# A change to a kernel

A Trainium2 kernel in raw Bass. Each change is traced through the code before it is run; then its result is given, and at the end why.

## The inputs

From the reference program:

~~~python
D_MODEL = 1024
BATCH = 1
SEQ = 256
DEPTH = 2
N_META = 16
BLK = 128
PAD = BLK - N_META
ROPE_THETA = 10000.0
EPS = 1e-6
NEG = -1e30
FOX_HEADS = 8
FOX_DH = 64
MLA_HEADS = 8
MLA_NOPE = 64
MLA_ROPE = 32
MLA_V = 64
MLA_QLORA = 384
MLA_KVLORA = 256
SWA_HEADS = 8
SWA_KV_HEADS = 2
SWA_DH = 64
WINDOW = 128
BRANCH_W = 512
N_BRANCH = 3
SPLIT_SIZES = (
    FOX_HEADS * FOX_DH, FOX_HEADS * FOX_DH, FOX_HEADS * FOX_DH, FOX_HEADS, BRANCH_W,
    MLA_QLORA, MLA_KVLORA, MLA_ROPE, BRANCH_W,
    SWA_HEADS * SWA_DH, SWA_KV_HEADS * SWA_DH, SWA_KV_HEADS * SWA_DH, BRANCH_W,
    N_BRANCH * D_MODEL,
)
N_IN = sum(SPLIT_SIZES)
MIX_W = D_MODEL // 4
N_BRANCH_2 = 4
CHUNK = 64
ROPE_BASE = 10000.0
CONV_K = 4
RET_HEADS = 4
RET_DK = MIX_W // RET_HEADS
RET_DV = MIX_W // RET_HEADS
SSD_HEADS = 4
SSD_P = MIX_W // SSD_HEADS
SSD_N = 128
SSD_GROUPS = 2
SSD_CONV_CH = MIX_W + 2 * SSD_GROUPS * SSD_N
GLA_HEADS = 4
GLA_DK = MIX_W // (2 * GLA_HEADS)
GLA_DV = MIX_W // GLA_HEADS
def setup_inputs(seed=0):
    out = dict(first_inputs(seed))
    for name, value in second_inputs(seed + 1).items():
        if name != "x":
            out[name + "_2"] = value
    return out
def setup_inputs(seed=0):
    import zlib
    import numpy as np
    out = dict(_drawn_inputs(seed))
    spreads = {}
    factors = {'norm_g': 3.106,
     'g_cq': 8.0,
     'g_ckv': 6.299,
     'sinks': 5.607,
     'ret_norm_g_2': 20.437,
     'ssd_conv_b_2': 3.099,
     'ssd_norm_g_2': 11.948,
     'gla_b_alpha_2': 3.5,
     'gla_norm_g_2': 21.0,
     'ml_conv_b_2': 7.532,
     'ml_b_i_2': 64.0,
     'ml_norm_g_2': 22.315,
     'final_norm_g_2': 7.742,
     'ffn_norm_g_2': 6.651}
    for name, (base, spread) in spreads.items():
        noise = np.random.default_rng([zlib.crc32(name.encode()), seed]).standard_normal(out[name].shape)
        drawn = base * np.exp(spread * noise) if base else spread * noise
        out[name] = jnp.asarray(drawn.astype(out[name].dtype))
    for name, factor in factors.items():
        out[name] = (out[name] * factor).astype(out[name].dtype)
    return out
~~~

## The kernel

This version passes the check below. Parts that the changes do not touch are left out, as marked.

~~~python
from contextlib import ExitStack
import numpy as np
import concourse.bass as bass
from concourse import mybir
F32 = mybir.dt.float32
F32R = mybir.dt.float32r
U32 = mybir.dt.uint32
ALU = mybir.AluOpType
ACT = mybir.ActivationFunctionType
AX = mybir.AxisListType
P = 128
D = 1024
KT = D // P
DEPTH = 2
META = 16
# ... lines 16 to 27 left out
LV = [64, 32, 16, 8, 4, 2, 1]
FF = 2816
EXPERTS = 8
NF = FF // P
CAP = 104
# ... lines 33 to 38 stand in the diff
TILES = 3 * UPS
def constants():
    f = np.float32
    cols, parts = {}, []
    def put(name, a):
        full = np.zeros((P, a.shape[1]), f)
        full[:a.shape[0]] = a
        at = sum(x.shape[1] for x in parts)
# ... lines 47 to 76 left out
    first = sum(x.shape[1] for x in parts)
# ... lines 78 to 84 left out
    put("iota", np.tile(np.arange(1, CAP + 1, dtype=f), (P, 1)))
    put("first", np.tile(np.arange(8, 0, -1, dtype=f), (P, 1)))
# ... lines 87 to 92 left out
def build(nc, a, consts, out, events):
    ccols, _, c_shared, c_first = constants()
    with ExitStack() as ctx:
# ... lines 96 to 120 left out
        def carve(*shape):
            n = int(np.prod(shape))
            top[0] += n
            first = top[0] - n
# ... lines 125 to 150 left out
        sq = carve(KT, TA)
        rstd = carve(2, TA)
        eps = carve(4)
# ... lines 154 to 157 left out
        stat = carve(2, 16)
        mark = top[0] = -(-top[0] // 8) * 8
        def const(name, parts=P):
            at, n = ccols[name]
            if at < c_shared:
                return cs[0:parts, at:at + n]
            if at < c_first:
                return cs1[0:parts, at - c_shared:at - c_shared + n]
            return cs2[0:parts, at - c_first:at - c_first + n]
# ... lines 167 to 186 left out
        T = SEQ
# ... lines 188 to 197 left out
        par2 = carve(620)
# ... lines 199 to 217 left out
        for place in (at_xbc, upper):
# ... lines 219 to 226 left out
        ytok = sq.rearrange("p a b -> p (a b)")[:, 0:2 * D].rearrange("p (t d) -> p t d", t=2)
        x2, h2 = x[:, :, META:TA], h[:, :, 0:T]
# ... lines 229 to 246 left out
        raw, raw_r = map(list, zip(*[carve_both(2048) for _ in range(6)]))
        top[0] = mark
        hi_f, hi_r = zip(*[high_places(2048) for _ in range(HI)])
# ... lines 250 to 262 left out
        act_f, act_h = high_places(2, 2 * CAP)
        act_l = high_places(2, 2 * CAP)[1]
        act_e = carve(2, 2 * P)
        gt_r = high_places(T)[1]
        pall_f, pall_r = zip(*[high_places(2, CAP) for _ in range(2)])
        htok_f, htok_h = high_places(2, D)
        htok_l = high_places(2, D)[1]
        route = carve(18, 16)
# ... lines 271 to 277 left out
        passes = route[:, 17, 0:1].bitcast(mybir.dt.int32)
        banks = [ctx.enter_context(nc.psum_tensor(f"bank{i}", [P, 512], F32)) for i in range(8)]
        ACC = banks[0:2]
        SB = banks[2:4]
        TB = banks[4:6]
        XB = banks[6]
        OB = banks[7]
        sems, counts = {}, {}
        value_of = [None]
        def family(name):
            if name not in sems:
                sems[name] = ctx.enter_context(nc.semaphore(name))
                counts[name] = 0
            return sems[name]
        def sig(name, *key, by=1):
            s = family(name)
            counts[name] += by
            new[(name, *key)] = counts[name]
            value_of[0] = s, counts[name]
            return s, by
        def at(name, *key):
            return family(name), events.get((name, *key), 1)
        w_loaded = [family(f"w_loaded{i}") for i in range(NSLOT)]
        block = ctx.enter_context(nc.Block())
        unit = {}
# ... lines 303 to 313 left out
        def full(eng, *name):
            n = unit[name]
            eng.wait_ge(*at(f"acc_full{n % 2}", *name))
            return ACC[n % 2]
        def free(*name):
            n = unit[name]
            s = family(f"acc_free{n % 2}")
            value_of[0] = s, n // 2 + 1
            return s, 1
        def evacuated(*name):
            n = unit[name]
            return family(f"acc_free{n % 2}"), n // 2 + 1
# ... lines 326 to 332 left out
            def settle(self):
                if self.last:
                    self.eng.wait_ge(*self.last)
        pcol, pcol2, param_dmas = {}, {}, []
# ... lines 337 to 339 left out
        def pc(name, i=0, parts=P, at_=0):
            c, par_ = (pcol1[name][0] + i, par1) if name in pcol1 else (pcol2[name][0] + i, par2)
            return par_[at_:at_ + parts, c:c + 1]
# ... lines 343 to 402 left out
        R = [r for l in range(DEPTH) for r in ropes(l)] + [r for l in range(DEPTH) for r in ropes2(l)]
# ... lines 404 to 407 left out
        NORM_SETS = (range(0, 3), range(3, 7))
# ... lines 409 to 465 left out
        YB = [*SB, *TB]
# ... lines 467 to 478 left out
        def mlp(pe, l, total):
            def down(c):
                f0, nf = STEPS[c]
                for F in range(f0, f0 + nf):
# ... lines 483 to 486 left out
                    for j in range(KT):
                        for i, (w_, a_) in enumerate(((high, a_h), (low, a_h), (high, a_l))):
                            ins = pe.matmul(YB[j // 2][:, (j % 2) * T:(j % 2 + 1) * T], w_[:, j * P:(j + 1) * P], a_,
                                            start=(F == 0 and j % 2 == 0 and i == 0), stop=(F == NF - 1 and i == 2),
                                            skip_group_check=True)
                    ins.then_inc(*sig("down_done", F))
            for c, (f0, nf) in enumerate(STEPS):
                for f in range(nf):
# ... lines 495 to 506 left out
                    order = [(m, k, i) for m in range(2) for k in range(KT) for i in range(3)]
                    if F == 0:
                        order = [(m, k, i) for m in range(2) for k in range(KT) for i in (0, 2)] + \
                            [(m, k, 1) for m in range(2) for k in range(KT)]
                    for m, k, i in order:
# ... lines 512 to 514 left out
                        w_, h_, event = ((high, src[0], "h_high"), (high, src[1], "h_ready"), (low, src[0], None))[i]
# ... lines 516 to 526 left out
        def transposes(pe, g):
# ... lines 528 to 532 left out
            p, bank, side = sm[g % 2], TB[g % 2], XB[0:META, 2 * P * (g % 2):2 * P * (g % 2 + 1)]
# ... lines 534 to 569 left out
        def up_tile(g, half):
            return 2 * g + half if g < 2 else 4 + 3 * (g - 2) + half
        def down_tile(d):
            return 3 * d + 6 if d < UPS - 2 else TILES - UPS + d
        def turns(eng, body):
            eng.wait_ge(*at("passes_known"))
            n = eng.value_load(passes[0:1, :], min_val=1, max_val=PASSES)
            with eng.Fori(0, n) as p:
                body(p)
            return n
        def tile_done(p, n):
# ... lines 581 to 617 stand in the diff
                                            start=(t == 0 and part is htok_h), stop=(t == 1 and part is htok_l))
# ... lines 619 to 624 stand in the diff
                                           picked[0:CAP, (4 * j + k) * P:(4 * j + k + 1) * P], const("ident", CAP)[:, 0:CAP])
                    if j:
                        for t in range(2):
                            ins = pe.matmul(OB[0:CAP, 4 * CAP:4 * CAP + 1], pall_f[e % 2][:, t, :],
                                            route[:, 5, 8 * t + e:8 * t + e + 1], start=(t == 0), stop=(t == 1))
                    ins.then_inc(family("m_gathered"), 1)
            def slot_turn(p, e):
                pe.wait_ge(family("m_he"), p * 2 * EXPERTS + min(2 * e + 4, 2 * EXPERTS))
                for t in range(2):
                    ins = pe.transpose(XB[0:CAP, t * P:(t + 1) * P], pall_f[e % 2][:, t, :], const("ident"))
                ins.then_inc(family("m_gt_full"), 1)
            def up(p, g):
# ... lines 637 to 641 left out
                for half in range(2):
# ... lines 643 to 649 left out
                    ins.then_inc(family("m_done"), 1)
            def turn(p, g):
                pe.wait_ge(family("m_hidden"), p * UPS + g + 1)
# ... lines 653 to 656 left out
            def down(p, d):
                e, c = divmod(d, HALF)
                n = down_tile(d)
                pe.wait_ge(family("m_split"), p * TILES + n + 1)
# ... lines 661 to 678 stand in the diff
                    for part in (ye_h, ye_l):
# ... lines 680 to 685 stand in the diff
                for g in range(UPS + 2):
                    e, c = divmod(g, HALF)
                    if g < UPS:
                        up(p, g)
# ... lines 690 to 695 left out
                    if c == 8 and e + 1 < EXPERTS:
                        if e:
                            pe.wait_ge(family("m_added"), p * 4 * EXPERTS + 4 * e)
                        gather(p, e + 1)
                    if c == 9 and e + 1 < EXPERTS:
# ... lines 701 to 726 stand in the diff
            act.wait_ge(*at("top_diff"))
            A(route[:, 7, 0:2], route[:, 6, 0:2], ACT.Exp).then_inc(*sig("top_exp"))
            def high(p, n):
                act.wait_ge(family(f"m_raw{n % RAW}"), p * (16 * TILES // RAW) + 16 * (n // RAW + 1))
                act.wait_ge(*tile_done(p, n - HI))
                cp(hi_r[n % HI], raw[n % RAW]).then_inc(family("m_high"), 1)
            def he_high(p, e, j):
                act.wait_ge(family("m_gathered"), p * 2 * EXPERTS + 2 * e + j + 1)
                cp(he_h[e % 2][:, 4 * j:4 * j + 4, :], (XB, OB)[j][:, 0:4 * CAP].rearrange("p (k c) -> p k c", k=4))\
                    .then_inc(family("m_he_high"), 1)
            def picked_out(p, e):
                for j in range(2):
                    act.wait_ge(family("m_picked"), p * 2 * EXPERTS + 2 * e + j + 1)
                    cp(picked[0:CAP, 512 * j:512 * j + 512], (XB, OB)[j][0:CAP, :]).then_inc(family("m_picked_out"), 1)
            def expert_in(p, e):
                he_high(p, e, 0)
                he_high(p, e, 1)
# ... lines 744 to 751 stand in the diff
                    e, c = divmod(s, HALF)
                    if c == 3 and e:
                        y_high(p, e - 1)
                    if s < UPS:
# ... lines 756 to 760 left out
                    if s == UPS:
                        high(p, down_tile(UPS - 2))
                        high(p, down_tile(UPS - 1))
                    if 1 <= s <= UPS:
# ... lines 765 to 773 stand in the diff
                        expert_in(p, e + 1)
# ... lines 775 to 783 stand in the diff
            S3, TS, TTn = V.scalar_tensor_tensor, V.tensor_scalar, V.tensor_tensor
            def both(i):
                return route[:, i, :].rearrange("p (t e) -> p t e", t=2)
            lt, eq, oh1, oh2, sel, gate, pos = both(0), both(1), both(2), both(3), both(4), both(5), both(8)
# ... lines 788 to 824 stand in the diff
            st(V.reciprocal(route[:, 13, 0:2], route[:, 12, 0:2]))
            st.settle()
            st(TTn(route[:, 14, 0:2], route[:, 13, 0:2], route[:, 7, 0:2], ALU.mult))
            st.settle()
# ... lines 829 to 845 stand in the diff
                TTn(raw_r[n % RAW], raw[n % RAW], hi_f[n % HI], ALU.subtract).then_inc(family("m_split"), 1)
            def he_low(p, e, j):
                dve.wait_ge(family("m_he_high"), p * 2 * EXPERTS + 2 * e + j + 1)
                if j:
# ... lines 850 to 861 stand in the diff
                    dve.wait_ge(family("m_y_high"), p * 2 * EXPERTS + 2 * e + j + 1)
                    TTn(ye_l[0:CAP, part], SB[j][0:CAP, :], ye_f[0:CAP, part], ALU.subtract).then_inc(family("m_y_low"), 1)
            def add(p, e, r):
# ... lines 865 to 872 stand in the diff
                        y_low(p, e - 1)
                    if s < UPS:
                        low(p, up_tile(s, 0))
                        if s == 0:
# ... lines 877 to 882 left out
                    if 1 <= s <= UPS:
                        g = s - 1
                        dve.wait_ge(family("m_tanh"), p * UPS + g + 1)
                        S3(out=hid[2 + g % 2][0:CAP, 0:T], in0=hid[g % 2][0:CAP, 0:T], scalar=1.0,
                           in1=ACC[g % 2][0:CAP, 0:T], op0=ALU.add, op1=ALU.mult).then_inc(family("m_silu"), 1)
                        dve.wait_ge(family("m_silu"), p * UPS + g + 1)
                        S3(out=act_e[0:CAP, g % 2, :], in0=hid[2 + g % 2][0:CAP, 0:T],
                           scalar=slot_gate[0:CAP, g // HALF % 2:g // HALF % 2 + 1], in1=ACC[g % 2][0:CAP, T:2 * T], op0=ALU.mult, op1=ALU.mult).then_inc(family("m_hidden"), 1)
                    if s >= 2:
                        dve.wait_ge(family("m_act_high"), p * UPS + s - 1)
# ... lines 893 to 896 left out
                    if 4 <= c < 8 and e:
                        add(p, e - 1, c - 4)
                    if c == 4 and e + 1 < EXPERTS:
                        place(p, e + 1)
# ... lines 901 to 915 stand in the diff
                n = unit[name] = len(unit)
                if n >= 2:
# ... lines 918 to 923 stand in the diff
                    ins = pe.matmul(out(bank), lhsT, rhs, start=(i == 0), stop=(i == len(mms) - 1))
                ins.then_inc(*sig(f"acc_full{unit[name] % 2}", *name))
                if chunk is not None:
                    last_use[chunk] = (f"acc_full{unit[name] % 2}", *name)
# ... lines 928 to 935 left out
            def split_pieces(src, kt, c, cuts):
                n, first = len(chunks), len(tiles)
# ... lines 938 to 943 left out
            def gemm3(name, ch, c0, m, operands, out, slots=tuple(range(KT)), key=None, src=(hh, hl), half=None):
                n, first, high, low = ch
# ... lines 946 to 949 left out
                bank = ACC[unit[name] % 2] if half else open_group(name)
                kinds = ((high, src[0], "h_high"), (high, src[1], "h_ready"), (low, src[0], None))
                kt = range(len(slots))
                order = [(k, i) for k in kt for i in range(3)]
                if key is not None:
                    order = [(k, i) for k in kt for i in (0, 2)] + [(k, 1) for k in kt]
                for k, i in order:
                    w_, h_, event = kinds[i]
# ... lines 958 to 970 left out
            def gemm3_two(names, ch, cols, m, lo, n, key, src=(hh, hl), between=None):
                first, high, low = ch[1:]
                tile = max(i for i in range(first, len(tiles)) if tiles[i][1] < cols[1] + m)
                two = [open_group(name) for name in names]
                kinds = ((high, src[0], "h_high"), (low, src[0], None), (high, src[1], "h_ready"))
                for part in ((0, 1), (2,)):
                    if part == (2,) and between:
                        between()
                    for name, bank, c0 in zip(names, two, cols):
# ... lines 980 to 983 left out
                        for k in range(KT):
                            for i in part:
                                w_, h_, event = kinds[i]
# ... lines 987 to 999 left out
            def total(bank, key, acc, n):
# ... lines 1001 to 1010 left out
            for j in range(KT):
                bank = open_group(("xt", j))
# ... lines 1013 to 1147 left out
            for l in range(DEPTH):
# ... lines 1149 to 1208 left out
                bank = open_group(("rt", l))
# ... lines 1210 to 1213 left out
                for t in range(2):
                    bank = open_group(("sxt", l, t))
# ... lines 1216 to 1240 left out
                for n in range(4):
                    for j in range(KT):
# ... lines 1243 to 1246 left out
                        gemm3(("br2", l, n, j // 2), ch, j % 4 * P, P, lambda w_, h_: (w_, h_[:, 0:T]),
                              lambda b: b[:, j % 2 * T:(j % 2 + 1) * T], slots=(0, 1), src=y2_places[n][1:],
                              key=None if j else ("branch2", l, n), half=j % 2)
                        if n < 2 and j % 4 in GATED:
                            gate_units(1)
                for j in range(KT):
# ... lines 1253 to 1282 stand in the diff
                if n >= NSLOT:
                    sp.wait_ge(*at(*last_use[n - NSLOT]))
                for o, k, c, src in chunks[n]:
                    sp.dma_start(wring[n % NSLOT][:, o:o + k * c].rearrange("p (k c) -> p k c", k=k), src)\
                        .then_inc(*sig(f"w_loaded{n % NSLOT}", n, by=16))
            def mlp_step(c):
                f0, nf = STEPS[c]
                if c >= 3:
                    sp.wait_ge(*at("down_done", sum(STEPS[c - 3]) - 1))
                lo, hi = f0 * P, (f0 + nf) * P
                for m, w in enumerate((a["ffn_w1_2"], a["ffn_w3_2"])):
                    sp.dma_start(mring[c % 3][:, 2048 * m:2048 * m + KT * nf * P].rearrange("p (k c) -> p k c", k=KT),
                                 w[0][:, lo:hi].rearrange("(k p) c -> p k c", p=P)).then_inc(*sig(f"mlp_w13_{c % 3}", c, by=16))
# ... lines 1296 to 1306 left out
            for n in range(mid):
# ... lines 1308 to 1313 left out
                if n >= params2_from[0]:
                    for dst, src in later[:6]:
                        sp.dma_start(dst, src, allow_slow_non_contiguous=True)\
                            .then_inc(*sig("mix_gains" if len(later) == len(param_dmas) - n1 else "params2", by=16))
                        later = later[1:]
            assert not later
            sp.wait_ge(*at("mix_done", 0))
            for c in range(12):
                if c == 2:
                    sp.wait_ge(*at("up1", 1))
                    for i in range(2):
                        sp.wait_ge(*at("raw_moved", i))
                mlp_step(c)
            for n in range(mid, len(chunks)):
# ... lines 1328 to 1339 stand in the diff
            pl = Steps(pool, "pool_own")
            pl(pool.memset(eps[:, 0:1], EPS))
            pl.settle()
            pl(pool.memset(eps[:, 1:2], EPS * EPS))
# ... lines 1344 to 1374 left out
        def _(act):
            A, cp = nc.scalar.activation, nc.scalar.copy
# ... lines 1377 to 1381 left out
            def freed_by(i):
                s_, _, _ = tiles[i]
# ... lines 1384 to 1387 left out
            def high_parts(until, done=None):
                while high_no[0] < until and (done is None or freed_by(high_no[0]) <= done):
                    i = high_no[0]
                    high_no[0] += 1
                    s_, c0, c1 = tiles[i]
                    n, kt, c, first = splits[s_]
# ... lines 1394 to 1438 left out
                        raw_tile(("raw", l), raw1, "norm_g0", x, k, TA)
# ... lines 1440 to 1606 left out
            for l in range(DEPTH):
# ... lines 1608 to 1768 left out
                if l == 0:
# ... lines 1770 to 1777 left out
                    for F in range(NF):
# ... lines 1779 to 1783 left out
                        act_high(F)
                        if F + 1 < NF:
                            down_high(F + 1)
                        if F >= NF - 2:
# ... lines 1788 to 1805 stand in the diff
            st = Steps(dve, "dve_own")
            for b in TB:
                st(V.memset(b[0:P, 0:META], 0.0))
            dve.wait_ge(*at("memory_set"))
# ... lines 1810 to 1854 left out
            def low_until(until):
                while low_no[0] < until:
                    i = low_no[0]
                    low_no[0] += 1
                    s_, c0, c1 = tiles[i]
# ... lines 1860 to 1934 left out
                st(V.tensor_tensor_scan(tsc[0:8, 2, :], const("ones", 8)[:, 0:1].broadcast_to((8, TA)),
                                        tsc[0:8, 3, :], 0.0, ALU.mult, ALU.add))
# ... lines 1937 to 2133 left out
                st(V.tensor_tensor_scan(dst, const("ones")[n0:n1_, 0:1].broadcast_to((n1_ - n0, T)), src, 0.0,
                                        ALU.mult, op))
# ... lines 2136 to 2158 left out
            for l in range(DEPTH):
# ... lines 2160 to 2376 left out
                for n in range(4):
                    for j in range(KT // 2):
# ... lines 2379 to 2382 left out
                        two = slice(2 * j, 2 * j + 2)
# ... lines 2384 to 2419 left out
                if l == 0:
# ... lines 2421 to 2447 left out
                    dve.wait_ge(*at("down_done", NF - 1))
                    st(V.tensor_copy(stat[0:1, 0, 14:15], stat[0:1, 0, 13:14]), sig("ffn_done"))
                    for j in range(KT):
                        st(TTn(x2[:, j, :], YB[j // 2][:, (j % 2) * T:(j % 2 + 1) * T], x2[:, j, :], ALU.add),
# ... lines 2452 to 2469 stand in the diff
    from concourse.bass_utils import run_bass_kernel_spmd
    arrays = {name: np.ascontiguousarray(v) for name, v in inputs.items()}
    arrays["consts"] = constants()[1]
    w1, w3, w2 = (arrays.pop(f"moe_w{i}_2")[0] for i in (1, 3, 2))
    moe = np.empty((EXPERTS, HALF, 3, P, 2048), np.float32)
# ... lines 2475 to 2491 left out
~~~

## The check

Each version is built for the chip and then run in the instruction-level simulator with its race detector on. The run must end, and the outputs must be finite and agree with the reference within bounds. A version can fail by a data race, a semaphore race, a deadlock, NaN or inf, wrong values, a read of memory that it has not written, or a refusal by the build. The simulator fills memory that was never written with NaN and refuses most reads of bytes that still belong to an earlier tile.

## Change 1, to the kernel above

~~~diff
--- before.py
+++ after.py
@@ -33,6 +33,7 @@
 PASSES = -(-SEQ // CAP)
 W2B = 384
 RAW = 8
+AHEAD_MOE = 6
 HI = 4
 HALF = NF // 2
 UPS = EXPERTS * HALF
@@ -581,37 +582,39 @@
             return family("m_done"), p * TILES + n + 1 + RAW
         def gained(k):
             return (asc, tsc)[k // 4][:, k % 4, 0:T]
-        token_root, token_scale = route[:, 17, 8:10], route[:, 17, 10:12]
-        def moe_pe(pe, gemm, open_group):
-            two = [open_group(("logit", t)) for t in range(2)]
-            for k in range(KT):
-                pe.wait_ge(*at("gained", k))
-                c = pcol2["router"][0] + 8 * k
+        token_root, token_scale, token_sum = route[:, 17, 8:10], route[:, 17, 10:12], route[:, 17, 12:14]
+        flat_h = h.rearrange("p a b -> p (a b)")
+        gain_row, square_out = flat_h[:, 0:D], [flat_h[:, D + i * T:D + (i + 1) * T] for i in range(4)]
+        def by_bank(v):
+            return v.rearrange("p (a q c) -> p q a c", a=2, q=2)
+        def moe_pe(pe, logit, open_group):
+            def tokens(c):
                 for t in range(2):
-                    ins = pe.matmul(two[t][:, 0:8], gained(k)[:, t * P:(t + 1) * P], par2[:, c:c + 8],
-                                    start=(k == 0), stop=(k == KT - 1))
-                    if k == KT - 1:
-                        ins.then_inc(*sig(f"acc_full{unit['logit', t] % 2}", "logit", t))
+                    for k in range(4):
+                        ins = pe.transpose(YB[2 * t + c][:, k * P:(k + 1) * P], gained(4 * c + k)[:, t * P:(t + 1) * P],
+                                           const("ident"))
+                    ins.then_inc(*sig("htok_full", t, c))
+            tokens(0)
+            logit(KT - 1)
             pe.sem_inc(family("m_done"), 1)
             pe.wait_ge(*at("squares_added", ("ffn", 1), False))
             for t in range(2):
                 ins = pe.matmul(XB[:, t:t + 1], sq[:, 0, t * P:(t + 1) * P], const("ones")[:, 0:1], start=True, stop=True)
             ins.then_inc(*sig("token_sums", 0))
-            for t in range(2):
-                for c in range(2):
-                    for k in range(4):
-                        ins = pe.transpose(YB[2 * t + c][:, k * P:(k + 1) * P], gained(4 * c + k)[:, t * P:(t + 1) * P],
-                                           const("ident"))
-                    ins.then_inc(*sig("htok_full", t, c))
+            tokens(1)
             pe.wait_ge(*at("chosen"))
             sel0, sel1, tri = route[:, 4, 0:8], route[:, 4, 8:16], act_e[:, 0, 0:P]
-            gemm(("place", 0), [(tri, sel0)], lambda b: b[:, 0:8])
-            gemm(("place", 1), [(const("ones"), sel0), (tri, sel1)], lambda b: b[:, 0:8])
-            gemm(("total",), [(const("ones"), sel0), (const("ones"), sel1)], lambda b: b[:, 0:8])
-            pe.wait_ge(*evacuated("total"))
+            bank = open_group(("place",))
+            for i, (c, lhsT, rhs, last) in enumerate(((0, tri, sel0, True), (8, const("ones"), sel0, False), (8, tri, sel1, True),
+                                                      (16, const("ones"), sel0, False), (16, const("ones"), sel1, True))):
+                ins = pe.matmul(bank[:, c:c + 8], lhsT, rhs, start=(i == 0), stop=last, skip_group_check=True)
+            ins.then_inc(*sig(f"acc_full{unit['place',] % 2}", "place"))
+            pe.wait_ge(*evacuated("place"))
             def gather(p, e):
                 pe.wait_ge(family("m_pall"), p * EXPERTS + e + 1)
                 for j in range(2):
+                    if e == 0:
+                        pe.wait_ge(*at("htok_low", 1, j))
                     for t in range(2):
                         for part in (htok_h, htok_l):
                             ins = pe.matmul((XB, OB)[j][0:CAP, :], pall_r[e % 2][:, t, :], part[:, t, 512 * j:512 * j + 512],
@@ -619,6 +622,8 @@
                     ins.then_inc(family("m_picked"), 1)
             def spread(p, e):
                 pe.wait_ge(family("m_picked_out"), p * 2 * EXPERTS + 2 * e + 2)
+                if e == 0:
+                    pe.wait_ge(*at("gates_known"))
                 for j in range(2):
                     for k in range(4):
                         ins = pe.transpose((XB, OB)[j][:, k * CAP:(k + 1) * CAP],
@@ -661,18 +666,23 @@
                 pe.wait_ge(family("m_act"), p * UPS + d + 1)
                 if c == 0 and e:
                     pe.wait_ge(family("m_y_low"), p * 2 * EXPERTS + 2 * e)
-                for f in range(2):
-                    for half in range(2):
-                        at_ = f * D + 512 * half
-                        for i, (a_, w_) in enumerate(((act_h, hi_r[n % HI]), (act_h, raw_r[n % RAW]), (act_l, hi_r[n % HI]))):
-                            ins = pe.matmul(SB[half][0:CAP, :], a_[:, d % 2, f * CAP:(f + 1) * CAP], w_[:, at_:at_ + 512],
-                                            start=(c == 0 and f == 0 and i == 0),
-                                            stop=(c == HALF - 1 and f == 1 and i == 2))
+                halves = [(f, half) for f in range(2) for half in range(2)]
+                if c == HALF - 1:
+                    halves.sort(key=lambda v: v[1])
+                for f, half in halves:
+                    at_ = f * D + 512 * half
+                    for i, (a_, w_) in enumerate(((act_h, hi_r[n % HI]), (act_h, raw_r[n % RAW]), (act_l, hi_r[n % HI]))):
+                        ins = pe.matmul(SB[half][0:CAP, :], a_[:, d % 2, f * CAP:(f + 1) * CAP], w_[:, at_:at_ + 512],
+                                        start=(c == 0 and f == 0 and i == 0),
+                                        stop=(c == HALF - 1 and f == 1 and i == 2))
+                    if c == HALF - 1 and (f, half) == (1, 0):
+                        ins.then_inc(family("m_half"), 1)
                 ins.then_inc(family("m_done"), 1)
             def scatter(p, e, r):
                 if r == 0:
                     pe.wait_ge(family("m_gt"), p * EXPERTS + e + 1)
-                    pe.wait_ge(family("m_y_low"), p * 2 * EXPERTS + 2 * e + 2)
+                if r % 2 == 0:
+                    pe.wait_ge(family("m_y_low"), p * 2 * EXPERTS + 2 * e + r // 2 + 1)
                 if r >= 2:
                     pe.wait_ge(family("m_added"), p * 4 * EXPERTS + 4 * e + r - 1)
                 for j in range(2):
@@ -680,6 +690,15 @@
                         ins = pe.matmul((XB, OB)[r % 2][:, j * T:(j + 1) * T], part[0:CAP, (2 * r + j) * P:(2 * r + j + 1) * P],
                                         gt_r[0:CAP, :], start=(part is ye_h), stop=(part is ye_l))
                 ins.then_inc(family("m_scattered"), 1)
+            def turn_out(p, r):
+                pe.wait_ge(family("m_added"), p * 4 * EXPERTS + 4 * (EXPERTS - 1) + r + 1)
+                if r >= 2:
+                    pe.wait_ge(family("m_out_squares"), p * 8 + 2 * r - 2)
+                for t in range(2):
+                    for j in range(2):
+                        c = r // 2 * T + j * P
+                        ins = pe.transpose(YB[2 * t + r % 2][:, c:c + P], x2[:, 2 * r + j, t * P:(t + 1) * P], const("ident"))
+                    ins.then_inc(family("m_out_full"), 1)
             def body(p):
                 gather(p, 0)
                 spread(p, 0)
@@ -701,26 +720,40 @@
                         spread(p, e + 1)
                     if c == 10:
                         slot_turn(p, e)
-                for r in range(4):
+                for r in range(3):
                     scatter(p, EXPERTS - 1, r)
-                pe.wait_ge(family("m_added"), p * 4 * EXPERTS + 4 * EXPERTS)
+                turn_out(p, 0)
+                scatter(p, EXPERTS - 1, 3)
+                for r in range(1, 4):
+                    turn_out(p, r)
+                pe.wait_ge(family("m_out_sums"), p + 1)
+                pe.wait_ge(family("m_out_gained"), p * 4 + 4)
             turns(pe, body)
         def moe_sync(sp):
+            order = {}
+            for g in range(UPS):
+                order.update({up_tile(g, half): (g, half) for half in range(2)})
+                order[down_tile(g)] = g, 2
+            def load(p, n):
+                s_, j = order[n % TILES]
+                sp.wait_ge(family("m_done"), p * TILES + n + 1)
+                sp.dma_start(raw[n % RAW], a["moe"][s_ // HALF, s_ % HALF, j]).then_inc(family(f"m_raw{n % RAW}"), 16)
             def body(p):
-                for g in range(UPS + 2):
-                    parts = [(g, half) for half in range(2)] if g < UPS else []
-                    for s_, j in parts + ([(g - 2, 2)] if g >= 2 else []):
-                        n = up_tile(s_, j) if j < 2 else down_tile(s_)
-                        sp.wait_ge(family("m_done"), p * TILES + n + 1)
-                        sp.dma_start(raw[n % RAW], a["moe"][s_ // HALF, s_ % HALF, j]).then_inc(family(f"m_raw{n % RAW}"), 16)
-            turns(sp, body)
+                for n in range(AHEAD_MOE, TILES + AHEAD_MOE):
+                    load(p, n)
+            for n in range(AHEAD_MOE):
+                load(0, n)
+            sp.wait_ge(*at("logits"))
+            sp.dma_start(gain_row, a["final_norm_g_2"].rearrange("(r d) -> r d", r=1).broadcast_to((P, D)))\
+                .then_inc(*sig("gain_row", by=16))
+            return turns(sp, body)
         def moe_act(act):
             A, cp = nc.scalar.activation, nc.scalar.copy
             act.wait_ge(*at("token_sums", 0))
             A(token_root, XB[:, 0:2], ACT.Sqrt, bias=eps[:, 0:1], scale=1.0 / D).then_inc(*sig("token_root", 0))
             act.wait_ge(*at("token_scale", 0))
-            for t in range(2):
-                for c in range(2):
+            for c in range(2):
+                for t in range(2):
                     act.wait_ge(*at("htok_full", t, c))
                     A(htok_h[:, t, 512 * c:512 * c + 512], YB[2 * t + c][:, :], ACT.Identity, scale=token_scale[:, t:t + 1])\
                         .then_inc(*sig("htok_high", t, c))
@@ -744,8 +777,11 @@
                 A(slot_gate[0:CAP, e % 2:e % 2 + 1], OB[0:CAP, 4 * CAP:4 * CAP + 1], ACT.Copy, scale=0.5)\
                     .then_inc(family("m_slot_gate"), 1)
             def y_high(p, e):
-                act.wait_ge(*tile_done(p, down_tile(HALF * e + HALF - 1)))
                 for j in range(2):
+                    if j:
+                        act.wait_ge(*tile_done(p, down_tile(HALF * e + HALF - 1)))
+                    else:
+                        act.wait_ge(family("m_half"), p * EXPERTS + e + 1)
                     cp(ye_h[0:CAP, 512 * j:512 * j + 512], SB[j][0:CAP, :]).then_inc(family("m_y_high"), 1)
             def body(p):
                 for s in range(UPS + 2):
@@ -765,9 +801,6 @@
                         act.wait_ge(*tile_done(p, up_tile(s - 1, 1)))
                         A(hid[(s - 1) % 2][0:CAP, 0:T], ACC[(s - 1) % 2][0:CAP, 0:T], ACT.Tanh, scale=0.5)\
                             .then_inc(family("m_tanh"), 1)
-                    if c == 0 and e:
-                        act.wait_ge(family("m_gt_full"), p * EXPERTS + e)
-                        cp(gt_r[0:CAP, :], XB[0:CAP, 0:T]).then_inc(family("m_gt"), 1)
                     if c == 9 and e + 1 < EXPERTS:
                         picked_out(p, e + 1)
                     if c == 10 and e + 1 < EXPERTS:
@@ -775,9 +808,20 @@
                     if s >= 2:
                         act.wait_ge(family("m_turned"), p * UPS + s - 1)
                         cp(act_h[:, s % 2, :], TB[s % 2][:, 0:2 * CAP]).then_inc(family("m_act_high"), 1)
+                        if c == 0 and e:
+                            act.wait_ge(family("m_gt_full"), p * EXPERTS + e)
+                            cp(gt_r[0:CAP, :], XB[0:CAP, 0:T]).then_inc(family("m_gt"), 1)
                         if s < UPS:
                             high(p, down_tile(s - 2))
                 y_high(p, EXPERTS - 1)
+                for r in range(4):
+                    for t in range(2):
+                        if r >= 2:
+                            act.wait_ge(family("m_out_squares"), p * 8 + 2 * r + t - 3)
+                        act.wait_ge(family("m_out_full"), p * 8 + 2 * r + t + 1)
+                        A(square_out[2 * (r % 2) + t], YB[2 * t + r % 2][:, r // 2 * T:r // 2 * T + T], ACT.Square,
+                          accum_out=route[:, 16, 4 * t + r:4 * t + r + 1]).then_inc(family("m_out_squares"), 1)
+                act.wait_ge(family("m_out_sums"), p + 1)
             turns(act, body)
         def moe_dve(dve, st):
             V = nc.vector
@@ -788,37 +832,55 @@
             m1, m2, dd, fm = route[:, 9, 0:2], route[:, 10, 0:2], route[:, 6, 0:2], route[:, 11, 0:2]
             def wide(v):
                 return v.unsqueeze(2).broadcast_to((P, 2, 8))
+            dve.wait_ge(*at("logits"))
+            st.settle()
+            st(V.tensor_copy(lt, OB[:, 0:16].rearrange("p (t e) -> p t e", t=2)))
+            def first_max(best, onehot):
+                st.settle()
+                st(V.tensor_reduce(best, lt, AX.X, ALU.max))
+                st.settle()
+                st(TTn(eq, lt, wide(best), ALU.is_equal))
+                st.settle()
+                for t in range(2):
+                    st(TTn(eq[:, t, :], eq[:, t, :], const("first"), ALU.mult))
+                st.settle()
+                st(V.tensor_reduce(fm, eq, AX.X, ALU.max))
+                st.settle()
+                st(TTn(onehot, eq, wide(fm), ALU.is_equal))
+                st.settle()
+            first_max(m1, oh1)
+            st(TS(act_e[:, 0, 0:P], const("segmask")[:, 0:P], 0.0, None, ALU.is_equal))
             dve.wait_ge(*at("token_root", 0))
             st(V.reciprocal(token_scale, token_root), sig("token_scale", 0))
-            st.settle()
-            for t in range(2):
-                b = full(dve, "logit", t)
-                st(TS(lt[:, t, :], b[:, 0:8], token_scale[:, t:t + 1], None, ALU.mult), free("logit", t))
-            def first_max(best, onehot):
-                st.settle()
-                st(V.tensor_reduce(best, lt, AX.X, ALU.max))
-                st.settle()
-                st(TTn(eq, lt, wide(best), ALU.is_equal))
-                st.settle()
-                for t in range(2):
-                    st(TTn(eq[:, t, :], eq[:, t, :], const("first"), ALU.mult))
-                st.settle()
-                st(V.tensor_reduce(fm, eq, AX.X, ALU.max))
-                st.settle()
-                st(TTn(onehot, eq, wide(fm), ALU.is_equal))
-                st.settle()
-            first_max(m1, oh1)
             st(S3(out=lt, in0=oh1, scalar=NEG, in1=lt, op0=ALU.mult, op1=ALU.add))
             first_max(m2, oh2)
-            st(TTn(dd, m2, m1, ALU.subtract), sig("top_diff"))
-            st(TS(act_e[:, 0, 0:P], const("segmask")[:, 0:P], 0.0, None, ALU.is_equal))
             st(TTn(sel, oh1, oh2, ALU.add), sig("chosen"))
-            for t in range(2):
-                for c in range(2):
+            st(TTn(dd, m2, m1, ALU.subtract))
+            st.settle()
+            st(TTn(dd, dd, token_scale, ALU.mult), sig("top_diff"))
+            def tokens_low(c):
+                for t in range(2):
                     part = slice(512 * c, 512 * c + 512)
                     dve.wait_ge(*at("htok_high", t, c))
                     st(S3(out=htok_l[:, t, part], in0=YB[2 * t + c][:, :], scalar=token_scale[:, t:t + 1],
-                          in1=htok_f[:, t, part], op0=ALU.mult, op1=ALU.subtract))
+                          in1=htok_f[:, t, part], op0=ALU.mult, op1=ALU.subtract), sig("htok_low", t, c))
+            def place(p, e):
+                if e >= 2:
+                    dve.wait_ge(family("m_gt_full"), p * EXPERTS + e - 1)
+                for t in range(2):
+                    ins = TS(pall_r[e % 2][:, t, :], const("iota"), pos[:, t, e:e + 1], None, ALU.is_equal)
+                ins.then_inc(family("m_pall"), 1)
+            tokens_low(0)
+            b = full(dve, "place")
+            st(V.tensor_reduce(route[:, 15, 0:1], b[:, 16:24], AX.X, ALU.max))
+            st(TTn(pos, sel, b[:, 0:16].rearrange("p (t e) -> p t e", t=2), ALU.mult), free("place"))
+            st.settle()
+            st(TS(route[:, 15, 1:2], route[:, 15, 0:1], CAP + 0.5, 1.0, ALU.is_gt, ALU.add))
+            st(TS(route[:, 15, 2:3], route[:, 15, 0:1], 2 * CAP + 0.5, None, ALU.is_gt))
+            st.settle()
+            st(TTn(passes, route[:, 15, 1:2], route[:, 15, 2:3], ALU.add), sig("passes_known"))
+            place(0, 0)
+            tokens_low(1)
             dve.wait_ge(*at("top_exp"))
             st(TS(route[:, 12, 0:2], route[:, 7, 0:2], 1.0, None, ALU.add))
             st.settle()
@@ -829,17 +891,8 @@
             st(TTn(gate, oh1, wide(route[:, 13, 0:2]), ALU.mult))
             st(TTn(eq, oh2, wide(route[:, 14, 0:2]), ALU.mult))
             st.settle()
-            st(TTn(gate, gate, eq, ALU.add))
-            for t in range(2):
-                b = full(dve, "place", t)
-                st(TTn(pos[:, t, :], sel[:, t, :], b[:, 0:8], ALU.mult), free("place", t))
-            b = full(dve, "total")
-            st(V.tensor_reduce(route[:, 15, 0:1], b[:, 0:8], AX.X, ALU.max), free("total"))
-            st.settle()
-            st(TS(route[:, 15, 1:2], route[:, 15, 0:1], CAP + 0.5, 1.0, ALU.is_gt, ALU.add))
-            st(TS(route[:, 15, 2:3], route[:, 15, 0:1], 2 * CAP + 0.5, None, ALU.is_gt))
-            st.settle()
-            st(TTn(passes, route[:, 15, 1:2], route[:, 15, 2:3], ALU.add), sig("passes_known"))
+            st(TTn(gate, gate, eq, ALU.add), sig("gates_known"))
+            dve.wait_ge(*at("gain_row"))
             assert PASSES == 3
             def low(p, n):
                 dve.wait_ge(family("m_high"), p * TILES + n + 1)
@@ -850,12 +903,6 @@
                     dve.wait_ge(family("m_slot_gate"), p * EXPERTS + e + 1)
                 TTn(he_l[e % 2][:, 4 * j:4 * j + 4, :], (XB, OB)[j][:, 0:4 * CAP].rearrange("p (k c) -> p k c", k=4),
                     he_f[e % 2][:, 4 * j:4 * j + 4, :], ALU.subtract).then_inc(family("m_he"), 1)
-            def place(p, e):
-                if e >= 2:
-                    dve.wait_ge(family("m_gt_full"), p * EXPERTS + e - 1)
-                for t in range(2):
-                    ins = TS(pall_r[e % 2][:, t, :], const("iota"), pos[:, t, e:e + 1], None, ALU.is_equal)
-                ins.then_inc(family("m_pall"), 1)
             def y_low(p, e):
                 for j in range(2):
                     part = slice(512 * j, 512 * j + 512)
@@ -865,8 +912,11 @@
                 dve.wait_ge(family("m_scattered"), p * 4 * EXPERTS + 4 * e + r + 1)
                 v = x2[:, 2 * r:2 * r + 2, :]
                 TTn(v, (XB, OB)[r % 2][:, :].rearrange("p (j c) -> p j c", j=2), v, ALU.add).then_inc(family("m_added"), 1)
+            def out_gained(p, r):
+                dve.wait_ge(family("m_out_squares"), p * 8 + 2 * r + 1)
+                TTn(ytok[:, 0, r * T:(r + 1) * T], YB[r % 2][:, r // 2 * T:r // 2 * T + T], gain_row[:, r * T:(r + 1) * T],
+                    ALU.mult).then_inc(family("m_out_gained"), 1)
             def body(p):
-                place(p, 0)
                 for s in range(UPS + 2):
                     e, c = divmod(s, HALF)
                     if c == 3 and e:
@@ -901,15 +951,20 @@
                     if c == 10 and e + 1 < EXPERTS:
                         he_low(p, e + 1, 0)
                         he_low(p, e + 1, 1)
-                y_low(p, EXPERTS - 1)
-                for r in range(4):
-                    add(p, EXPERTS - 1, r)
                 dve.wait_ge(family("m_gt_full"), p * EXPERTS + EXPERTS)
                 TS(pos, pos, -float(CAP), None, ALU.add).then_inc(family("m_moved"), 1)
                 dve.wait_ge(family("m_moved"), p + 1)
-            n = turns(dve, body)
-            dve.wait_ge(family("m_added"), n * (EXPERTS * 4))
-            V.memset(route[:, 16, 1:2], 0.0).then_inc(*sig("moe_added"))
+                place(p + 1, 0)
+                y_low(p, EXPERTS - 1)
+                add(p, EXPERTS - 1, 0)
+                for r in range(1, 4):
+                    add(p, EXPERTS - 1, r)
+                    out_gained(p, r - 1)
+                out_gained(p, 3)
+                dve.wait_ge(family("m_out_squares"), p * 8 + 8)
+                V.tensor_reduce(token_sum, route[:, 16, 0:8].rearrange("p (t r) -> p t r", t=2), AX.X, ALU.add)\
+                    .then_inc(family("m_out_sums"), 1)
+            turns(dve, body)
         @block.tensor
         def _(pe):
             def open_group(name):
@@ -918,6 +973,14 @@
                     old = next(k for k, v in unit.items() if v == n - 2)
                     pe.wait_ge(*evacuated(*old))
                 return ACC[n % 2]
+            def logit(k):
+                pe.wait_ge(*at("gained", k))
+                c = pcol2["router"][0] + 8 * k
+                for t in range(2):
+                    ins = pe.matmul(OB[:, 8 * t:8 * t + 8], gained(k)[:, t * P:(t + 1) * P], par2[:, c:c + 8],
+                                    start=(k == 0 and t == 0), stop=(k == KT - 1), skip_group_check=True)
+                if k == KT - 1:
+                    ins.then_inc(*sig("logits"))
             def gemm(name, mms, out, chunk=None):
                 bank = open_group(name)
                 for i, (lhsT, rhs) in enumerate(mms):
@@ -1253,30 +1316,19 @@
                     if j % 2 == 0:
                         ch = split_chunk(a["w_out_2"], l, j * P, (j + 2) * P)
                     feat3(("wo2", l, j), ch, j % 2 * P, P, T, key=None if j else ("merged2", l))
+                    if l and not j:
+                        pe.sem_inc(family("m_done"), AHEAD_MOE)
+                    if l and j:
+                        logit(j - 1)
                 phase_end.append(len(tiles))
                 if l:
-                    pe.sem_inc(family("m_done"), RAW - 1)
+                    pe.sem_inc(family("m_done"), RAW - 1 - AHEAD_MOE)
                 if l == 0:
                     chunks_before_ffn[0] = len(chunks)
                     splits_before_ffn[0] = len(splits)
                     mlp(pe, l, total)
                 else:
-                    moe_pe(pe, gemm, open_group)
-            for k in range(KT):
-                if k % 4 == 0:
-                    pe.wait_ge(*at(("act_squares", "dve_squares")[k // 4]))
-            for t in range(2):
-                for k in range(KT):
-                    ins = pe.matmul(XB[:, t:t + 1], sq[:, k, t * P:(t + 1) * P], const("ones")[:, 0:1],
-                                    start=(k == 0), stop=(k == KT - 1))
-            ins.then_inc(*sig("token_sums", 1))
-            for c in range(2):
-                pe.wait_ge(*at(("act_gained", "dve_gained")[c]))
-                for t in range(2):
-                    for k in range(4):
-                        ins = pe.transpose(YB[2 * t + c][:, k * P:(k + 1) * P], h2[:, 4 * c + k, t * P:(t + 1) * P],
-                                           const("ident"))
-                    ins.then_inc(*sig("y_turned", t, c))
+                    moe_pe(pe, logit, open_group)
         @block.sync
         def _(sp):
             def ring_chunk(n):
@@ -1328,12 +1380,15 @@
                 if n < mid + 2:
                     sp.wait_ge(*at("up1", NF - 2 + n - mid))
                 ring_chunk(n)
-            moe_sync(sp)
-            for t in range(2):
-                for c in range(2):
-                    sp.wait_ge(*at(("act_scaled", "dve_scaled")[t], c))
-                    sp.dma_start(out[0, t * P:(t + 1) * P, 512 * c:512 * c + 512], ytok[:, t, 512 * c:512 * c + 512])\
-                        .then_inc(*sig("out_stored", by=16))
+            passes_done = moe_sync(sp)
+            for i in range(2):
+                sp.wait_ge(*at("act_scaled", i))
+                sp.dma_start(out[0, 0:P, 512 * i:512 * i + 512], ytok[:, 0, 512 * i:512 * i + 512])\
+                    .then_inc(*sig("out_stored", by=16))
+                sp.wait_ge(*at("dve_scaled", i))
+                for n in range(3 * i, 3 * i + 3):
+                    sp.wait_ge(family(f"m_raw{n}"), passes_done * (16 * TILES // RAW) + 16)
+                sp.dma_start(by_bank(out[0, P:2 * P, :])[:, i], by_bank(ytok[:, 1, :])[:, i]).then_inc(*sig("out_stored", by=16))
             sp.wait_ge(*at("out_stored"))
         @block.gpsimd
         def _(pool):
@@ -1788,18 +1843,11 @@
                             act.wait_ge(*at("up1", F))
                             high_parts(phase_end[DEPTH] + 2 * (F - NF + 3))
             moe_act(act)
-            st(A(stat[0:1, 1, 14:15], eps[0:1, 0:1], ACT.Sqrt))
-            act.wait_ge(*at("moe_added"))
-            st(A(sq[:, 0:4, 0:T], x2[:, 0:4, :], ACT.Square), sig("act_squares"))
-            for k in range(4):
-                st(A(h2[:, k, :], x2[:, k, :], ACT.Identity, scale=pc("final_g2", k)), sig("act_gained") if k == 3 else None)
-            act.wait_ge(*at("token_sums", 1))
-            st(A(token_root, XB[:, 0:2], ACT.Sqrt, bias=eps[:, 0:1], scale=1.0 / D), sig("token_root", 1))
+            st(A(token_root, token_sum, ACT.Sqrt, bias=eps[:, 0:1], scale=1.0 / D), sig("token_root", 1))
             act.wait_ge(*at("token_scale", 1))
             for c in range(2):
-                act.wait_ge(*at("y_turned", 0, c))
-                st(A(ytok[:, 0, 512 * c:512 * c + 512], YB[c][:, :], ACT.Identity, scale=token_scale[:, 0:1]),
-                   sig("act_scaled", c))
+                part = ytok[:, 0, 512 * c:512 * c + 512]
+                st(A(part, part, ACT.Identity, scale=token_scale[:, 0:1]), sig("act_scaled", c))
         @block.vector
         def _(dve):
             V = nc.vector
@@ -2452,18 +2500,13 @@
                            sig("mlp_added", 0, j))
                 else:
                     moe_dve(dve, st)
-            dve.wait_ge(*at("moe_added"))
-            st(TTn(sq[:, 4:8, 0:T], x2[:, 4:8, :], x2[:, 4:8, :], ALU.mult), sig("dve_squares"))
-            for k in range(4, KT):
-                st(TS(h2[:, k, :], x2[:, k, :], pc("final_g2", k), None, ALU.mult),
-                   sig("dve_gained") if k == KT - 1 else None)
             dve.wait_ge(*at("token_root", 1))
             st(V.reciprocal(token_scale, token_root), sig("token_scale", 1))
             st.settle()
-            for c in range(2):
-                dve.wait_ge(*at("y_turned", 1, c))
-                st(TS(ytok[:, 1, 512 * c:512 * c + 512], YB[2 + c][:, :], token_scale[:, 1:2], None, ALU.mult),
-                   sig("dve_scaled", c))
+            for q in range(2):
+                st(S3(out=by_bank(ytok[:, 1, :])[:, q], in0=YB[2 + q][:, :].rearrange("p (a c) -> p a c", a=2),
+                      scalar=token_scale[:, 1:2], in1=by_bank(gain_row)[:, q], op0=ALU.mult, op1=ALU.mult),
+                   sig("dve_scaled", q))
         return new
 def kernel(**inputs):
     import concourse.bacc as bacc
~~~

### Trace

1. The hunks in order.
- `AHEAD_MOE = 6`.
- `moe_pe` head: `token_sum`; `gain_row` and `square_out` alias `h`; logits move to `logit` in OB; the `tokens(c)` transposes go into YB; one `place` group, columns 0:24 of an ACC bank.
- `gather`, `spread`: waits on `htok_low`, `gates_known` at e == 0.
- `down`: last step sorted by half, `m_half`; `scatter` waits `m_y_low` per half.
- `turn_out`: x2 transposed into YB = SB, TB; `m_out_full`.
- `moe_sync`: six raw loads ahead, `gain_row` DMA.
- `moe_act`: order c, t; `y_high` per half; `gt_r` copy moved; Square with `accum_out` into `route[:, 16]`.
- `moe_dve`: reordered routing, `place(0, 0)` hoisted, `out_gained` into ytok, `token_sum`.
- PE: `logit(j - 1)` in the wo2 loop, `m_done` split 6 + 1; old tail removed.
- SP, ACT, DVE tails rewritten.

2. `m_done` counts. Before the body: 6 + (8 - 1 - 6) + 1 = 8 = RAW, matching `tile_done = p*TILES + n + 1 + RAW`. TILES = 3 * 88 = 264. `order`: up tiles 0..3, then 4,5,7,8,...; down tiles 6,9,...,261 for d < 86, then 176+86 = 262 and 263. Every index is covered. The last load, n = 269, needs 270 <= 8 + 264. It is reachable, no deadlock. n = 264 uses slot 0 and waits for 265 = `tile_done(256)`, the slot's last user.

3. `m_raw` counts. One pass is 33 loads a slot, 528. With the early load, slots 0..5 end at passes*528 + 16, and SP waits for exactly that for n = 0..2 and 3..5. `high` at pass p, tile n waits p*528 + 16*(n//8 + 1); the prefetch n = 264 is increment 34 of slot 0, i.e. 528 + 16. Consistent.

4. Do the six early loads overwrite live data? They are released by `pe.sem_inc(family("m_done"), AHEAD_MOE)` after the first wo2 unit of layer 1. The first carve is `raw, raw_r = ... range(6)` ahead of `top[0] = mark`; what overlaps those bytes, and what `feat3` waits on for `merged2`, stand in lines left out. The same holds for OB: `logit(0)` writes it inside the wo2 loop and its earlier readers are not printed. Open, not decidable.

5. Logits. Only (k 0, t 0) has `start`; it clears the bank's bits, so t = 1 overwrites columns 8:16 at k = 0 and adds afterwards. The place group behaves alike: columns 8:16 and 16:24 are first written with clear bits. The Trainium skill, PSUM, names this idiom for disjoint columns. Unscaled logits keep the argmax, as `token_scale` is positive; `dd` is scaled afterwards. DVE's read of `OB[:, 0:16]` precedes `chosen`, hence `gather`.

6. `tokens(0)` has no wait of its own. `logit(6)` has waited for `gained` 6, and 0..3 were waited earlier; `tokens(1)` follows `logit(7)`. The inputs are ready. `gather` waits `htok_low (1, j)`, emitted in order (0,0), (1,0), (0,1), (1,1), so both t are counted. XB's Sqrt read precedes `token_scale` and so `htok_low`.

7. `place(0, 0)` reads `pos` after `st.settle()`. In the body, `TS(pos, pos, -CAP)` follows `place(p, 7)`, ordered through `m_gt_full` 8. `place(p + 1, 0)` writes `pall[0]`, last read by `slot_turn(6)`, covered by that same count. `m_pall`: 1 + 7 per pass, then 9 for `gather(1, 0)`. Matches.

8. `down` halves. `m_half` fires after (1,0) completes SB[0]; ACT then reads SB[0] while PE writes SB[1], a different bank. `scatter` r = 0,1 reads `ye` columns 0:512 (needs 2e+1), r = 2,3 columns 512:1024 (2e+2). Correct.

9. `turn_out`, PE order: scatter 0,1,2, turn 0, scatter 3, turns 1..3. Turn 0 writes YB[0] = SB[0] and YB[2] = TB[0]. SB reads by `y_low` (16) were waited in scatter 2. TB reads belong to `m_act_high` and DVE's left-out low step, both before `m_act`, waited in `down`. DVE `add(1)` precedes `out_gained(0)`, so no cycle.

10. Who touches YB[0] around turn 2? `turn_out(p, 2)`: bank `YB[2*0 + 0]`, c = 256, writes columns 256:512. Its waits: `m_added` >= 31 and `m_out_squares` >= 2. DVE order: add 0, add 1, `out_gained(0)`, add 2, `out_gained(1)`, add 3. `out_gained(0)` reads `YB[0][:, 0:256]`. `m_added` 31 is add 2, issued after `out_gained(0)`. Turn 3 writes YB[1], waits `m_added` 32, add 3, issued after `out_gained(1)`. The Trainium skill, PSUM, gives the VectorE queue as strict FIFO; the reads are taken as closed, with no dedicated wait.

11. ACT against DVE on one bank. `out_gained(r)` waits `m_out_squares` 2r+1, the Square (r, t=0) on the same bank and columns. The next ACT read of YB[0] is (r=2, t=0), needing `m_out_full` 5, after turn 2, after add 2, after `out_gained(0)`. YB[1] likewise. `out_gained(2)` reads YB[0] after Square 5; later Squares read YB[2], YB[1], YB[3]. No overlap. PE turn 2 at t = 1 writes YB[2] after squares >= 2; turn 3 writes YB[1], YB[3] after squares >= 4. Closed.

12. `square_out` reuse: r >= 2 waits 2r+t-3, for r=2, t=0 the value 1, the earlier writer of slot 0. Offsets D + 4*256 = 2048 fit in `h`. `gain_row` lands after `logits`; DVE waits `gain_row`. `gained` lives in asc/tsc; other late readers of `h` are not printed.

13. ytok aliases `sq`. `out_gained` writes it; the last printed `sq` reader is `token_sums` 0, long before. Across passes the previous write is DVE's own, many semaphores back. `route[:, 16]` is read by the reduce; ACT waits `m_out_sums` before looping.

14. Tail. ACT's Sqrt of `token_sum` follows `m_out_sums`. ACT scales `ytok[:, 0]` after `token_scale` 1, the reciprocal issued after the reduce and after `out_gained(3)`; DVE's reciprocal waits `token_root` 1, downstream of the reduce. `by_bank`: "(a q c)" feature = a*512 + q*256 + c; YB[2+q] column a*256 + c holds r = 2a + q, feature r*256 + c. Equal. One PSUM tensor input per instruction.

15. Removed waits: PE's `m_added` 32 survives in turn 3; `moe_added` has no user left. `gt_r` copy at s = 88 (c 0, e 8) satisfies `s >= 2`. `m_out_gained` 4 guards the next pass's writes to SB; TB is covered by `m_out_sums`.

16. Weighing. No printed line gives a certain fault; counts, layouts and bank order agree. The riskiest printed access is turn 2's write into YB[0] beside `out_gained(0)`'s read, closed by `pe.wait_ge(family("m_added"), ... + r + 1)` on the later DVE add. The early raw loads, OB and `h` rest on lines left out; a fault there would be a data race. The forecast is a pass.

Verdict before the run: it passes the check (chance of passing: 62 in 100).

### Result

The version passed the check. It also gave the right result on a Trainium2 chip.

## Why change 1 passed

A near version failed with a data race:

~~~text
PsumBankConflict: PSUM bank conflict (core 0): PE WRITE(bank4) and the earlier Activation READ(bank4) both use PSUM bank 4, partitions 0-31, and nothing orders them: the earlier instruction is Activation instruction #1788 and engine PE is only synchronized with Activation instructions through #1787.
Prior Instruction I-24238 : ACT Activation wait:S[m_out_full]>=R[Activation_tmp_22674] out=[dt.float32@mem_low_set+13760:[[16832, 128], [1, 256]], dt.float32@mem_low_set+11748:[[16832, 128], [1, 1]]] in=[dt.float32@bank4_set:[[512, 128], [1, 256]], 0, 1, 0] func=ActivationFunctionType.Square  update:S[m_out_squares]++1
[cut]
~~~

From that version to this one:

~~~diff
--- before.py
+++ after.py
@@ -693,4 +693,6 @@
             def turn_out(p, r):
                 pe.wait_ge(family("m_added"), p * 4 * EXPERTS + 4 * (EXPERTS - 1) + r + 1)
+                if r >= 2:
+                    pe.wait_ge(family("m_out_squares"), p * 8 + 2 * r - 2)
                 for t in range(2):
                     for j in range(2):
~~~

The new `turn_out` fills each of the four YB banks twice: r = 0 and 2 write `YB[0]` and `YB[2]`, r = 1 and 3 write `YB[1]` and `YB[3]`, at column `r // 2 * T`. With `YB = [*SB, *TB]`, `YB[2]` is `TB[0]`, bank 4.

ACT's Square for (r = 0, t = 1) reads `YB[2][:, 0:T]`; turn 2 at t = 1 writes columns 256:512 of that bank. The columns are disjoint, but the Trainium skill, PSUM, states that two engines on one bank and quadrant collide whatever the addresses.

For t = 0 a chain through DVE exists: `out_gained(0)` waits `m_out_squares` 1, and `add(2)` follows it and raises `m_added` to 31. Before `add(2)`, DVE waits for no higher count, so that chain misses the Square on bank 4. The message shows this: an Activation Square on bank4 with `S[m_out_squares]++1`, #1788, while PE is synchronized through #1787. Its input is bank4 with no offset and 256 columns, which only the (0, 1) Square reads, and the next PE write into bank 4 in the code is turn 2's transposes at t = 1.

The line that closes it is `pe.wait_ge(family("m_out_squares"), p * 8 + 2 * r - 2)`. On the first pass it asks 2 at r = 2, both Squares of r = 0, and 4 at r = 3, covering bank 5. The increments sit on the Square instructions themselves.

The trace in hindsight. Step 11 decided it: "PE turn 2 at t = 1 writes YB[2] after squares >= 2; turn 3 writes YB[1], YB[3] after squares >= 4." No step is provably false. Step 16 ranked the DVE read of `YB[0]` as riskiest; the near version's run points to ACT's read of bank 4. Steps 4, 9 and 12 rested on left-out lines: the early `raw` loads, earlier readers of OB and `h`, and DVE's low step on TB. The race detector raised none of them. Step 10 took queue order as closing `out_gained(0)`'s read; the detector accepted it. The runs do not show how many passes ran, so the second-pass counts of steps 3 and 7 stay unconfirmed.

To carry over. When a change makes PE write one PSUM bank in two rounds, list every engine's read of the first round per bank and check that a wait before the second round counts each one. Disjoint columns do not help, and a chain through another engine may cover only some of the banks.
